# A change to a kernel

A Trainium2 kernel in raw Bass. Each change is traced through the code before it is run; then its result is given, and at the end why.

## The inputs

From the reference program:

~~~python
D_MODEL = 1024
BATCH = 1
SEQ = 512
DEPTH = 2
HEAD_DIM = 64
EPS = 1e-6
NEG_INF = -1e30
A_HEADS = 8
A_BRANCHES = ((128, 1), (512, 4), (2048, 16))
T5_BUCKETS = 32
T5_MAX_DIST = 1024
B_HEADS = 8
B_Q_RANK = 768
B_KV_RANK = 256
B_NOPE = 64
B_ROPE = 32
B_V = 64
ROPE_BASE = 10000.0
ATTN_BLOCK = 128
C_GROUPS = 8
C_GROUP_W = 64
C_CHUNK = 128
C_WIDTH = C_GROUPS * C_GROUP_W
D_HEADS = 8
GRID_W = 64
NA_ROWS = 8
NA_COLS = 16
FFN_HIDDEN = -(-8 * D_MODEL // (3 * 256)) * 256
A_WIDTH = A_HEADS * HEAD_DIM
D_WIDTH = D_HEADS * HEAD_DIM
EVEN_IN = 3 * A_WIDTH + B_Q_RANK + B_KV_RANK + B_ROPE
EVEN_MIX = A_WIDTH + B_HEADS * B_V
ODD_IN = 2 * C_WIDTH + 3 * D_WIDTH
ODD_MIX = C_WIDTH + D_WIDTH
N_EVEN = (DEPTH + 1) // 2
N_ODD = DEPTH // 2
DEPTH_2 = 1
HEAD_SIZE = 64
D_RWKV = D_MODEL
N_HEADS_RWKV = D_RWKV // HEAD_SIZE
DECAY_RANK = 64
AAA_RANK = 64
GATE_RANK = 128
VRES_RANK = 32
D_CONV = D_MODEL
CONV_WIDTH = 31
D_FF = 4 * D_MODEL
RMS_EPS = 1e-6
LN_EPS = 1e-5
DEPTH_3 = 1
def setup_inputs(seed=0):
    out = dict(first_inputs(seed))
    for name, value in second_inputs(seed + 1).items():
        if name != "x":
            out[name + "_2"] = value
    for name, value in third_inputs(seed + 2).items():
        if name != "x":
            out[name + "_3"] = value
    return out
def setup_inputs(seed=0):
    import zlib
    import numpy as np
    out = dict(_drawn_inputs(seed))
    spreads = {}
    factors = {'w_decay_up_2': 5.265,
     'k_k_2': 2.712,
     'gn_gain_2': 4.637,
     'gn_bias_2': 8.0,
     'conv_b_2': 8.0,
     'conv_ln_gain_2': 4.426,
     'conv_ln_bias_2': 8.0,
     'rel_bias_3': 6.65,
     'norm_mix_g_3': 3.576,
     'm_conv_w_3': 3.237,
     'm_conv_b_3': 200.0,
     'm_norm_g_3': 27.861,
     'da_lambda_3': 8.0,
     'da_norm_g_3': 25.915,
     'norm_ffn_g_3': 4.461,
     'ffn_conv_b_3': 4.79,
     'norm_ple_g_3': 200.0,
     'w_ple_gate_3': 28.744,
     'norm_final_g_3': 24.369,
     'p_3': 8.0,
     'w_ple_3': 8.0}
    for name, (base, spread) in spreads.items():
        noise = np.random.default_rng([zlib.crc32(name.encode()), seed]).standard_normal(out[name].shape)
        drawn = base * np.exp(spread * noise) if base else spread * noise
        out[name] = __import__('jax').numpy.asarray(drawn.astype(out[name].dtype))
    for name, factor in factors.items():
        out[name] = (out[name] * factor).astype(out[name].dtype)
    return out
~~~

## The kernel

This version passes the check below. Parts that the changes do not touch are left out, as marked.

~~~python
import math
from contextlib import ExitStack
import numpy as np
import concourse.bass as bass
from concourse import mybir
F32 = mybir.dt.float32
F32R = mybir.dt.float32r
ACT = mybir.ActivationFunctionType
ALU = mybir.AluOpType
AX = mybir.AxisListType.X
P = 128
S = 512
ST = S // P
D = 1024
DT = D // P
# ... lines 16 to 25 left out
LINE = 16
# ... lines 27 to 29 left out
class Count:
    def __init__(self, nc, ctx, name, step=1, credit=8):
        self.sem = ctx.enter_context(nc.semaphore(name))
        self.step, self.credit = step, credit
        self.base = credit * step
    def done(self, n):
        return (n + 1) * self.step + self.base
    def freed(self, n, depth):
        return (n + 1 - depth) * self.step + self.base
# ... lines 39 to 86 left out
SQ = dict(ident=0, ones=1, flip=2, headones=3)
# ... lines 88 to 99 left out
def build(nc, a, out, scratch, stop=None):
    top = ExitStack()
    with top:
        counts = []
        def sem(name, step=1, credit=0):
            counts.append(Count(nc, top, name, step, credit))
            return counts[-1]
        def sb(ctx, name, shape):
            got = ctx.enter_context(nc.sbuf_tensor(name, shape, F32, allow_name_mangling=True))
            if 0 < math.prod(shape[1:]) % LINE <= LINE // 2:
                ctx.enter_context(nc.sbuf_tensor(name + "_end", [P, LINE // 2], F32, allow_name_mangling=True))
            return got
        def sb_both(ctx, name, shape):
            with nc.sbuf_tensor(name + "_cut", shape, F32R, allow_name_mangling=True) as seen:
# ... lines 114 to 147 left out
        pturned = sem("pturned", credit=8)
        pcopied = sem("pcopied", credit=8)
        mixed = sem("mixed", credit=8)
        outdone = sem("outdone", credit=8)
        copied_act, copied_dve = pcopied, weighed
        tail_lo, early_lo, half_cut = weighed, pcopied, mixed
        consts_made = sem("consts_made")
        pool_did = sem("pool_did")
        ada_here = sem("ada_here", 16)
        ada_prod = sem("ada_prod")
        ada_sum = sem("ada_sum")
        ada_red = sem("ada_red")
        ada_pick = sem("ada_pick")
        both_sq = sem("both_sq")
        both_sum = sem("both_sum")
        shaped = sem("shaped")
        joined_sums = sem("joined_sums")
        mq = {n: sem("mq_" + n, 16 if n == "table" else 1) for n in ("table", "sq", "sum", "lo", "stat", "root", "ready", "kpe")}
        gated = sem("gated")
        mp = {n: sem("mp_" + n, 16 if n in ("stored", "rows", "last_rows", "band") else 1) for n in
              ("hi", "lo", "made", "took", "pre", "log", "e4", "stored", "conv", "rows", "last_rows", "band", "bcol_t")}
        en = {n: sem("en_" + n) for n in ("turned", "p_t", "ple", "rounded", "cut", "stat", "root", "scaled", "sg", "sig", "xdone", "sq", "sum", "y", "col", "rcol",
                                          "out_act", "out_dve")}
        mx = {n: sem("mx_" + n, 16 if n in ("spilled", "back") else 1) for n in ("both", "stat", "root", "shaped", "hi", "lo", "rounded", "cut", "act", "dve", "glu", "prod", "own", "zsum", "mean",
                                          "centered", "sq", "sqsum", "var", "scaled", "silu", "xr", "lo_in", "partsum", "spilled", "lo_act", "back")}
        rk = {n: sem("rk_" + n) for n in ("kk", "k2", "rks", "keysq", "keysum", "ss", "rn", "made", "spread", "bonsum", "bon", "ba", "ba_took",
                                          "ab", "ab_sb", "yinit", "ka", "mk_took", "tr", "tr_sb", "c", "p", "p_sb", "yy", "y", "w", "w_sb",
                                          "u", "u_sb", "h", "h_sb", "y_out", "yc", "ysq", "var", "rstd", "yn", "turn", "out", "fin")}
        mg = dict(words=mq["table"], root=mq["root"], wt=en["turned"], wt_took=mp["took"], sub=mx["centered"], vn=en["scaled"], mixed=mixed,
                  gated=gated, turned=turned)
        factor_spread, factor_turned, factor_copied = en["sum"], en["p_t"], en["ple"]
        with nc.Block() as block:
            @block.sync
            def _(sp):
# ... lines 182 to 187 stand in the diff
        ring, ring_cut = sb_both(top, "ring", [P, 2, SLAB])
        ring_hi_f, ring_hi = sb_both(top, "ring_hi", [P, 2, SLAB])
# ... lines 190 to 204 stand in the diff
        def projection(n, load, dmas=1):
            plan.append(dict(n=n, load=load, dmas=dmas, at=len(plan), s0=0, split=True, fresh=False, words=SLAB))
            return plan[-1]
        def follow(*fresh, plainly=(), from_zero=()):
            at = 0
            for g in plan:
                at = 0 if any(g is z for z in from_zero) else at
                g["s0"], at = at % 2, at + g["n"]
                g["split"] = not any(g is q for q in plainly)
                g["fresh"] = any(g is q for q in fresh)
        def plain(w, kt, c0, cols, k0=0):
            def load(sp, slot):
                return [sp.dma_start(slot[:, 0:kt * cols].rearrange("p (k c) -> p k c", k=kt),
                                     w[k0 * P:(k0 + kt) * P, c0:c0 + cols].rearrange("(k p) c -> p k c", p=P))]
            return load
        def listed(slabs):
            return projection(len(slabs), lambda sp, slot, j: slabs[j](sp, slot))
        def paired(w, n, width, second, c0=0):
            def load(sp, slot, j):
                v = slot[:, 0:DT * 512].rearrange("p (k c) -> p k c", k=DT)
                return [sp.dma_start(v[:, :, 256 * s:256 * s + 256],
                                     w[:, bass.ds(j * 256 + c0 + s * second, 256)].rearrange("(k p) c -> p k c", p=P)) for s in range(2)]
            return projection(n, load, dmas=2)
        def first_steps(g, steps, led, half0=0):
            g["steps"], g["led"], g["half0"] = steps, led, half0
        def issue(sp, g, j, idx):
            last = g["load"](sp, ring[:, idx[1], :], j, idx[1]) if g.get("by_slot") else g["load"](sp, ring[:, idx[1], :], j)
            for d in last:
                d.then_inc(weights_here[idx[1]].sem, 16)
        def run_ahead(sp, g, used, between=None):
            if g["at"] + 1 < len(plan) and g.get("ahead", True):
                nxt = plan[g["at"] + 1]
# ... lines 237 to 242 left out
        def tail_on_act(act, n, gain, both=None):
# ... lines 244 to 256 left out
        def tail_on_pool(pool, both=None):
# ... lines 258 to 270 left out
        def root_on_act(act, eps_col=0):
            act.wait_ge(summed.sem, summed.done(0))
            act.activation(r_row, bank[7][:], ACT.Sqrt, bias=eps[:, eps_col:eps_col + 1], scale=1.0 / D)
            act.activation(r_col[:], bank[6][:, 0:ST], ACT.Sqrt, bias=eps[:, eps_col:eps_col + 1], scale=1.0 / D).then_inc(rooted.sem, 1)
# ... lines 275 to 281 left out
        def project(g, lo, hi=None, src=None, cut_here=(), scalar=None, vector=None, kts=None, group=1, tiles=None, mode="ch", cols=None,
# ... lines 283 to 524 left out
            def reciprocals(dve):
                dve.wait_ge(rooted.sem, rooted.done(0))
                dve.reciprocal(r_col[:], r_col[:])
# ... lines 528 to 706 left out
            def part_on_act(act, i, n):
                if n == 0:
                    act.activation(k_hi(i), k_pair(i), ACT.Copy).then_inc(rounded.sem, 1)
                else:
                    act.activation(in_tiles(q_hi(i)), backward(q_pair(i)), ACT.Copy, scale=scale).then_inc(rounded.sem, 1)
            def part_on_dve(dve, i, n, past=0):
                dve.wait_ge(rounded.sem, rounded.done(past + i * 2 + n))
                if n == 0:
                    dve.tensor_tensor(k_lo(i), k_pair(i), k_hi(i).bitcast(F32), ALU.subtract)
                else:
                    dve.scalar_tensor_tensor(in_tiles(q_lo(i)), backward(q_pair(i)), scale, in_tiles(q_hi(i)).bitcast(F32), ALU.mult, ALU.subtract).then_inc(staged.sem, 1)
            return dict(parts=(q_hi, k_hi, q_lo, k_lo), act=part_on_act, dve=part_on_dve, n=2)
        def wide_operands(parts, q_pair, k_pair, scale):
            q_hi, k_hi = (lambda i, b=b: b[0:96, i % 2 * 2:i % 2 * 2 + 2, :] for b in parts[0:2])
            q_lo, k_lo = (lambda i, b=b: b[0:96, 2 * i:2 * i + 2, :] for b in parts[2:4])
            def part_on_act(act, i, n):
                if n == 0:
                    act.activation(k_hi(i), k_pair(i), ACT.Copy).then_inc(rounded.sem, 1)
                else:
                    act.activation(q_hi(i), q_pair(i), ACT.Copy, scale=scale).then_inc(rounded.sem, 1)
            def part_on_dve(dve, i, n):
                dve.wait_ge(rounded.sem, rounded.done(i * 2 + n))
                if n == 0:
                    dve.tensor_tensor(k_lo(i), k_pair(i), k_hi(i).bitcast(F32), ALU.subtract)
                else:
                    dve.scalar_tensor_tensor(q_lo(i), q_pair(i), scale, q_hi(i).bitcast(F32), ALU.mult, ALU.subtract).then_inc(staged.sem, 1)
            return dict(parts=(q_hi, k_hi, q_lo, k_lo), act=part_on_act, dve=part_on_dve, n=2)
        def pair_attention(ops, v_of, out_of, probs, probs_t, factor, biased=None, band=None, staged_first=False, beneath=None, each_pair=None,
                           act_extra=None, dve_extra=None, band_here=None, masked=None):
            PAIRS, B = 4, 4
            N = PAIRS * B
            q_hi, k_hi, q_lo, k_lo = ops["parts"]
# ... lines 739 to 747 stand in the diff
                        def score(s):
                            i, b = divmod(s, B)
                            if b == 0:
                                pe.wait_ge(staged.sem, staged.done(i))
                            own = slice(b * P, (b + 1) * P)
                            terms = ((q_hi, k_hi), (q_lo, k_hi), (q_hi, k_lo))
                            if band is not None:
                                pe.wait_ge(scores_left.sem, scores_left.freed(2 * s + 1, 4))
                                for n, (q, k) in enumerate(terms):
                                    for m, hp in enumerate(heads):
                                        last = nc.tensor.matmul(sc_ps[(2 * s + m) % 4][:], q(i)[hp, own], k(i)[hp, :], start=n == 0, stop=n == 2)
                                        if n == 2:
                                            last.then_inc(scored.sem, 1)
                                return
                            for m in range(2):
                                pe.wait_ge(scores_left.sem, scores_left.freed(2 * s + m, 4))
                                for n, (q, k) in enumerate(terms):
                                    last = nc.tensor.matmul(sc_ps[(2 * s + m) % 4][:], q(i)[:, m, own], k(i)[:, m, :], start=n == 0, stop=n == 2)
                                last.then_inc(scored.sem, 1)
                        def turn(s):
                            for m, copied in enumerate((copied_act, copied_dve)):
# ... lines 769 to 775 stand in the diff
                            if b == 0 and i >= 1:
                                pe.wait_ge(factor_copied.sem, factor_copied.done(i - 1))
                            if b == 0 and i >= 2:
                                pe.wait_ge(outdone.sem, outdone.done(i - 2))
                            pe.wait_ge(copied_act.sem, copied_act.done(s))
                            pe.wait_ge(copied_dve.sem, copied_dve.done(s))
                            for t in range(ST):
                                for m, hp in enumerate(heads):
                                    last = nc.tensor.matmul(o_ps[i % 2][hp, b * P:(b + 1) * P], v_of(i, m, t), probs_t[:, (2 * s + m) % 4, t * P:(t + 1) * P],
                                                            start=t == 0, stop=t == ST - 1)
                            last.then_inc(mixed.sem, 1)
                        def turn_factor(i):
                            pe.wait_ge(factor_spread.sem, factor_spread.done(i))
                            if i >= 1:
                                pe.wait_ge(outdone.sem, outdone.done(i - 1))
                            for b in range(B):
                                last = nc.tensor.transpose(o_ps[(i + 1) % 2][:, b * P:(b + 1) * P], spread[:, b * P:(b + 1) * P], ident)
                            last.then_inc(factor_turned.sem, 1)
                        score(0)
                        score(1)
                        for s in range(N):
                            turn(s)
                            if s + 2 < N:
                                score(s + 2)
                            if s > 0:
                                mix(s - 1)
                                if s % B == 0:
                                    turn_factor(s // B - 1)
                        mix(N - 1)
                        turn_factor(PAIRS - 1)
                    @block.vector
                    def _(dve):
                        def peak(s):
                            i, b = divmod(s, B)
                            for m in range(2):
                                u = 2 * s + m
                                c = u % 4
                                dve.wait_ge(scored.sem, scored.done(u))
                                dve.wait_ge(exped.sem, exped.freed(u, 4))
                                if band_here and b == 0 and m == 0:
                                    band_here(dve, i)
                                if band is not None:
                                    w0 = (3 - b) * P
                                    dve.tensor_tensor_reduce(biased[:, c, :], sc_ps[c][:], band(i, m)[:, w0:w0 + S], -1.0, 3.0e38,
                                                             ALU.add, ALU.min, negmax[:, c:c + 1]).then_inc(maxed.sem, 1)
                                else:
                                    dve.tensor_reduce(negmax[:, c:c + 1], sc_ps[c][:], AX, ALU.max, negate=True).then_inc(maxed.sem, 1)
# ... lines 823 to 829 stand in the diff
                                dve.wait_ge(factor_turned.sem, factor_turned.done(i - 1))
                            dve.reciprocal(recip[:], den[:, i % 2, :])
                            dve.drain()
                            dve.tensor_copy(spread[:].rearrange("p (u c) -> p u c", c=64), recip[:].unsqueeze(2).broadcast_to([P, 2 * B, 64])).then_inc(factor_spread.sem, 1)
                        def finish(i):
                            dve.wait_ge(mixed.sem, mixed.done(B * i + B - 1))
                            dve.wait_ge(factor_copied.sem, factor_copied.done(i))
                            if band is not None:
                                dve.tensor_tensor(in_tiles(out_of(i)), backward(o_ps[i % 2][:]), backward(factor[:, i % 2, :]), ALU.mult).then_inc(outdone.sem, 1)
                                return
                            dve.tensor_tensor(out_of(i), o_ps[i % 2][:], factor[:, i % 2, :], ALU.mult).then_inc(outdone.sem, 1)
                        if not staged_first:
                            for n in range(2):
                                ops["dve"](dve, 0, n)
                        peak(0)
                        peak(1)
                        for s in range(N):
                            i, b = divmod(s, B)
                            if b == 0 and i > 0:
                                spread_factor(i - 1)
                            copy(s)
                            if s + 2 < N:
                                peak(s + 2)
                            if b < 2 and i + 1 < PAIRS:
                                ops["dve"](dve, i + 1, b)
                            if b == 1 and i + 1 < PAIRS and each_pair:
                                each_pair(dve, i + 1)
                                dve.drain()
                            if b == 1 and i > 0:
                                finish(i - 1)
                            if dve_extra:
                                for u in (2 * b, 2 * b + 1):
                                    dve_extra(dve, i, u)
                        spread_factor(PAIRS - 1)
                        finish(PAIRS - 1)
                    @block.scalar
                    def _(act):
                        def expo(s):
                            i, b = divmod(s, B)
                            for m in range(2):
                                u = 2 * s + m
                                c = u % 4
                                act.wait_ge(maxed.sem, maxed.done(u))
                                act.wait_ge(pturned.sem, pturned.freed(u, 4))
                                act.activation(probs[:, c, :], biased[:, c, :] if band is not None else sc_ps[c][:], ACT.Exp, bias=negmax[:, c:c + 1],
                                               scale=1.0 if band is None else -1.0, accum_out=den[:, i % 2, 2 * b + m:2 * b + m + 1]).then_inc(exped.sem, 1)
# ... lines 876 to 882 stand in the diff
                                act.wait_ge(outdone.sem, outdone.done(i - 2))
                            act.activation(factor[:, i % 2, :], o_ps[(i + 1) % 2][:], ACT.Copy).then_inc(factor_copied.sem, 1)
                        if not staged_first:
                            for n in range(2):
                                ops["act"](act, 0, n)
                        expo(0)
                        expo(1)
                        for s in range(N):
                            i, b = divmod(s, B)
                            copy(s)
                            if b < 2 and i + 1 < PAIRS:
                                if i >= 1 and b == 0:
                                    act.wait_ge(scored.sem, scored.done(2 * B * i - 1))
                                ops["act"](act, i + 1, b)
                            if s + 2 < N:
                                expo(s + 2)
                            if b == 0 and i > 0:
                                copy_factor(i - 1)
                            if act_extra:
                                for u in (2 * b, 2 * b + 1):
                                    act_extra(act, i, u)
                        copy_factor(PAIRS - 1)
                    if beneath:
                        @block.sync
                        def _(sp):
                            beneath(sp)
                    if masked:
                        @block.gpsimd
                        def _(pool):
                            masked(pool)
                for c in (scored, maxed, exped, pturned):
                    c.advance(2 * N)
                for c in (copied_act, copied_dve, mixed):
# ... lines 916 to 919 left out
        def causal_attention(pairs, v_of, vdim, store, band, ops, at, beneath, last_band, act_extra, dve_extra):
            U, AHEAD = 8, 2
            with ExitStack() as ctx:
                probs, probs_t, biased = at
                q_hi, k_hi, q_lo, k_lo = ops["parts"]
                heads = [slice(0, 64), slice(64, 128)]
                negmax, den, recip = sb(ctx, "negmax", [P, 2]), sb(ctx, "den", [P, U]), sb(ctx, "recip", [P, U])
                sc_ps, pt_ps, o_ps = bank[0:2] + bank[6:8], bank[2:4], bank[4:6]
# ... lines 928 to 938 left out
                with nc.Block() as block:
                    @block.tensor
                    def _(pe):
                        def score(i, b):
# ... lines 943 to 945 left out
                            pe.wait_ge(maxed.sem, maxed.freed(i * U + 2 * b + 1, 4))
                            for n, (q, k) in enumerate(((q_hi, k_hi), (q_lo, k_hi), (q_hi, k_lo))):
                                for m, hp in enumerate(heads):
                                    last = nc.tensor.matmul(sc_ps[(2 * b + m) % 4][:, 0:keys(2 * b)], q(i)[hp, own], k(i)[hp, 0:keys(2 * b)], start=n == 0, stop=n == 2)
                                    if n == 2:
                                        last.then_inc(scored.sem, 1)
                        def turn(i, u):
                            pe.wait_ge(exped.sem, exped.done(i * U + u))
                            pe.wait_ge(pcopied.sem, pcopied.freed(i * U + u, 2))
                            for t in range(keys(u) // P):
                                last = nc.tensor.transpose(pt_ps[u % 2][:, t * P:(t + 1) * P], probs[:, u % 4, t * P:(t + 1) * P], ident)
                            last.then_inc(pturned.sem, 1)
                        def mix(i, u):
                            pe.wait_ge(pcopied.sem, pcopied.done(i * U + u))
                            pe.wait_ge(outdone.sem, outdone.freed(i * U + u, 2))
                            for t in range(keys(u) // P):
                                last = nc.tensor.matmul(o_ps[u % 2][:, 0:vdim], probs_t[:, u % 2, t * P:(t + 1) * P], v_of(i, u, t),
# ... lines 963 to 977 left out
                    def _(dve):
                        def peak(i, u):
                            b = u % 2
                            dve.wait_ge(scored.sem, scored.done(i * U + u))
                            dve.wait_ge(exped.sem, exped.freed(i * U + u, 2))
# ... lines 983 to 985 left out
                            dve.tensor_tensor_reduce(biased[:, b, 0:keys(u)], sc_ps[u % 4][:, 0:keys(u)], band(i)[:, w0:w0 + keys(u)], -1.0, 3.0e38,
                                                     ALU.add, ALU.min, negmax[:, b:b + 1]).then_inc(maxed.sem, 1)
                        def finish(i, u):
# ... lines 989 to 991 left out
                            store(dve, i, u, o_ps[u % 2], recip[:, u:u + 1]).then_inc(outdone.sem, 1)
# ... lines 993 to 1008 left out
                    def _(act):
                        def expo(i, u):
                            b = u % 2
                            act.wait_ge(maxed.sem, maxed.done(i * U + u))
                            act.wait_ge(pturned.sem, pturned.freed(i * U + u, 4))
                            act.activation(probs[:, u % 4, 0:keys(u)], biased[:, b, 0:keys(u)], ACT.Exp,
                                           bias=negmax[:, b:b + 1], scale=-1.0, accum_out=den[:, u:u + 1]).then_inc(exped.sem, 1)
                        def copy(i, u):
                            act.wait_ge(pturned.sem, pturned.done(i * U + u))
                            act.wait_ge(mixed.sem, mixed.freed(i * U + u, 2))
                            act.activation(probs_t[:, u % 2, 0:keys(u)], pt_ps[u % 2][:, 0:keys(u)], ACT.Copy).then_inc(pcopied.sem, 1)
# ... lines 1020 to 1038 left out
                for c in (scored, maxed, exped, pturned, pcopied, mixed, outdone):
# ... lines 1040 to 1135 left out
        with ExitStack() as ctx:
# ... lines 1137 to 1143 left out
            with nc.Block() as block:
# ... lines 1145 to 1167 left out
                def _(pe):
                    pe.wait_ge(loaded.sem, loaded.done(1))
                    for k in range(DT):
                        if k == 4:
                            pe.wait_ge(mx["back"].sem, mx["back"].done(0))
                        for t in range(ST):
                            last = nc.tensor.transpose(bank[k][:, t * P:(t + 1) * P], xtok[:, t, k * P:(k + 1) * P], ident)
                        last.then_inc(turned.sem, 1)
                    pe.wait_ge(padded.sem, padded.done(5))
                    for n, (c0, heads) in enumerate(((0, 8), (0, 8), (8, 4), (8, 4))):
                        pe.wait_ge(dve_took.sem, dve_took.done(n))
                        nc.tensor.matmul(bank[n][0:heads, :], table[:, c0:c0 + heads], onehot[:, n // 2, n % 2 * S:n % 2 * S + S],
                                         start=True, stop=True).then_inc(turned.sem, 1)
                @block.vector
                def _(dve):
# ... lines 1183 to 1190 left out
                    for n, heads in enumerate((8, 8, 4, 4)):
                        dve.wait_ge(turned.sem, turned.done(DT + n))
                        cols = slice(n % 2 * S, n % 2 * S + S)
                        dve.tensor_tensor(toep[0:heads, n // 2, cols], bank[n][0:heads, :], mask8[0:heads, n // 2, cols],
# ... lines 1195 to 1211 left out
                def _(pool):
                    for c, v in enumerate((EPS, LN_EPS, GN_EPS, EPS * EPS)):
                        pool.memset(eps[:, c:c + 1], v)
# ... lines 1215 to 1229 left out
        def cut_beneath(g, tiles, tiles_at, pieces_at, after=None):
# ... lines 1231 to 1265 left out
        def ending(gain):
# ... lines 1267 to 1283 left out
            with ExitStack() as ctx:
                p_t, ple, sg, otok = sb(ctx, "p_t", [P, 2, S]), sb(ctx, "ple", [P, DT, S]), sb(ctx, "sg3", [P, DT, S]), sb(ctx, "otok", [P, ST, D])
                sq_last = work[:, 0, :]
                with nc.Block() as block:
# ... lines 1288 to 1297 left out
                    def _(pe):
# ... lines 1299 to 1302 left out
                        for k in P_TILES:
                            for t in range(ST):
                                last = nc.tensor.transpose(tile_of(k)[:, t * P:(t + 1) * P], p_tok[:, t, k * P:(k + 1) * P], ident)
# ... lines 1306 to 1327 left out
                        for n, q in enumerate(OUT):
# ... lines 1329 to 1340 left out
                            for i in range(4):
# ... lines 1342 to 1344 left out
                                last = nc.tensor.transpose(tile_of(q)[:, i * P:(i + 1) * P], sg[:, k, t * P:(t + 1) * P], ident)
                            last.then_inc(tile_done.sem, 1)
                    @block.scalar
                    def _(act):
# ... lines 1349 to 1354 left out
                        act.activation(r_row, bank[6][:], ACT.Sqrt, bias=eps[:, 0:1], scale=1.0 / D).then_inc(en["root"].sem, 1)
# ... lines 1356 to 1375 left out
                        act.activation(r_col[:], bank[7][:, 0:ST], ACT.Sqrt, bias=eps[:, 0:1], scale=1.0 / D).then_inc(en["rcol"].sem, 1)
                        until(act, "rcol", 1)
                        for n in range(1, 2 * ST, 2):
                            t = n % ST
                            act.wait_ge(tile_done.sem, tile_done.done(2 * DT + n))
                            act.activation(otok[:, t, n // ST * S:n // ST * S + S], tile_of(OUT[n])[:], ACT.Copy, scale=r_col[:, t:t + 1]).then_inc(en["out_act"].sem, 1)
                    @block.vector
                    def _(dve):
# ... lines 1384 to 1409 left out
                        dve.reciprocal(r_col[:], r_col[:])
                        dve.drain().then_inc(en["rcol"].sem, 1)
                        for n in range(0, 2 * ST, 2):
                            t = n % ST
                            dve.wait_ge(tile_done.sem, tile_done.done(2 * DT + n))
                            dve.tensor_scalar(otok[:, t, n // ST * S:n // ST * S + S], tile_of(OUT[n])[:], r_col[:, t:t + 1], None, ALU.mult).then_inc(en["out_dve"].sem, 1)
# ... lines 1416 to 1422 left out
        def heads_to_channels(t, ss, factor, take, first=None, then=None, pe_first=None):
            with nc.Block() as block:
                @block.scalar
                def _(act):
                    act.drain()
                    act.activation(ss[:], ss[:], ACT.Sqrt, bias=eps[:, 0:1], scale=1.0 / P).then_inc(rooted.sem, 1)
# ... lines 1429 to 1457 left out
                def _(pe):
                    if pe_first:
                        pe_first(pe)
                    for k in range(4):
                        half = act_half if k % 2 else dve_half
                        pe.wait_ge(half.sem, half.done(k // 2))
                        for u in range(ST):
                            last = nc.tensor.transpose(bank[k][:, u * P:(u + 1) * P], t[:, u, k * P:(k + 1) * P], ident)
# ... lines 1466 to 1476 left out
        def mlstm(conv, rows, tri, bcol, cum, mv, o_tok, loads, ss, dump):
            MHD = 128
            with ExitStack() as ctx:
                wexp, probs, probs_t = (h_hi_f[:, c:c + 2, :] for c in (0, 2, 4))
                negmax, den, floor = sb(ctx, "m_negmax", [P, 2]), sb(ctx, "m_den", [P, ST]), sb(ctx, "m_floor", [P, ST])
                absden = sb(ctx, "m_absden", [P, ST])
                sc_ps, pt_ps, o_ps = bank[0:2] + bank[6:8], bank[2:4], bank[4:6]
# ... lines 1484 to 1494 left out
                with nc.Block() as block:
                    @block.tensor
                    def _(pe):
                        def score(i, u):
                            pe.wait_ge(weighed.sem, weighed.freed(i * ST + u, 4))
                            nc.tensor.matmul(sc_ps[u][:, 0:keys(u)], conv[i][:, u * P:(u + 1) * P], conv[4 + i][:, 0:keys(u)], start=True, stop=True).then_inc(scored.sem, 1)
                        def turn(i, u):
                            pe.wait_ge(weighed.sem, weighed.done(i * ST + u))
                            pe.wait_ge(pcopied.sem, pcopied.freed(i * ST + u, 2))
                            for t in range(u + 1):
                                last = nc.tensor.transpose(pt_ps[u % 2][:, t * P:(t + 1) * P], probs[:, u % 2, t * P:(t + 1) * P], ident)
                            last.then_inc(pturned.sem, 1)
                        def mix(i, u):
                            pe.wait_ge(pcopied.sem, pcopied.done(i * ST + u))
                            pe.wait_ge(outdone.sem, outdone.freed(i * ST + u, 2))
                            for t in range(u + 1):
                                last = nc.tensor.matmul(o_ps[u % 2][:, 0:MHD], probs_t[:, u % 2, t * P:(t + 1) * P], mv[:, t, bass.ds(i * MHD, MHD)],
# ... lines 1512 to 1520 left out
                        for t in range(ST):
                            last = nc.tensor.transpose(bank[5][:, t * MH:(t + 1) * MH], cum[:, t * P:(t + 1) * P], ident[0:MH, 0:MH])
# ... lines 1523 to 1527 left out
                    def _(dve):
                        def peak(i, u):
                            b = u % 2
                            dve.wait_ge(exped.sem, exped.freed(i * ST + u, 2))
# ... lines 1532 to 1535 left out
                        def weigh(i, u):
# ... lines 1537 to 1539 left out
                            dve.wait_ge(pturned.sem, pturned.freed(i * ST + u, 2))
                            dve.scalar_tensor_tensor(probs[:, b, 0:keys(u)], sc_ps[u][:, 0:keys(u)], MHD ** -0.5, wexp[:, b, 0:keys(u)], ALU.mult, ALU.mult,
# ... lines 1542 to 1550 left out
                        def finish(i, u):
                            c = slice(u, u + 1)
                            dve.wait_ge(mixed.sem, mixed.done(i * ST + u))
                            dve.tensor_scalar(o_tok[:, u, bass.ds(i * MHD, MHD)], o_ps[u % 2][:, 0:MHD], absden[:, c], None, ALU.mult).then_inc(outdone.sem, 1)
# ... lines 1555 to 1573 left out
                    def _(act):
                        def expo(i, u):
                            b = u % 2
                            act.wait_ge(maxed.sem, maxed.done(i * ST + u))
                            act.wait_ge(weighed.sem, weighed.freed(i * ST + u, 2))
                            act.activation(floor[:, u:u + 1], floor[:, u:u + 1], ACT.Exp)
                            act.activation(wexp[:, b, 0:keys(u)], rows[i][u], ACT.Exp, bias=negmax[:, b:b + 1]).then_inc(exped.sem, 1)
                        def copy(i, u):
                            act.wait_ge(pturned.sem, pturned.done(i * ST + u))
                            act.wait_ge(mixed.sem, mixed.freed(i * ST + u, 2))
                            act.activation(probs_t[:, u % 2, 0:keys(u)], pt_ps[u % 2][:, 0:keys(u)], ACT.Copy).then_inc(pcopied.sem, 1)
# ... lines 1585 to 1598 left out
                        act.activation(dump[:, 0:1], eps[:, 0:1], ACT.Sqrt)
# ... lines 1600 to 1613 left out
                for c in (scored, maxed, exped, weighed, pturned, pcopied, mixed, outdone, pool_did):
# ... lines 1615 to 1621 left out
        def rwkv(rkv, a_t, ld, gate):
# ... lines 1623 to 1629 left out
            with ExitStack() as ctx:
# ... lines 1631 to 1652 left out
                heads = [slice(0, 64), slice(64, 128)]
# ... lines 1654 to 1686 left out
                both = (ident[0:64, 0:64], ident[64:128, 64:128])
                eye8 = mask("eye")
                with nc.Block() as block:
                    @block.tensor
                    def _(pe):
                        def products(to, cts, lhs, rhs, at=0):
                            for j, ct in enumerate(cts):
                                for n, hp in enumerate(heads):
# ... lines 1695 to 1697 left out
                        def level_products(g, l, lhs, rhs, odd):
                            moving, to = level_cols(rhs, l, odd), level_sum(g, l, not odd)
                            own = LCH // (4 << l)
                            for j, ct in enumerate(half[g]):
                                for hp in heads:
                                    last = nc.tensor.matmul(to[hp, j * own:(j + 1) * own, :], lhs[hp, ct, :], moving[hp, ct, :, :], start=True, stop=True)
                            return last
                        def sums(to, cts, *pairs, at=0):
                            for j, ct in enumerate(cts):
                                for q, (lhs, rhs) in enumerate(pairs):
                                    for hp in heads:
# ... lines 1709 to 1711 left out
                        def with_r_and_a(g, lhs, t):
                            for j in range(4):
                                ct = 4 * g + j
                                for hp in heads:
# ... lines 1716 to 1925 left out
                    def _(act):
# ... lines 1927 to 1935 left out
                        def log_table():
                            act.activation(r_col[:, 0:1], ones[:, 0:1], ACT.Ln)
# ... lines 1938 to 1946 left out
                        def logs(t):
                            until(act, "var", t)
                            act.activation(var[:], var[:], ACT.Ln, bias=eps[:, 2:3], scale=1.0 / HD)
# ... lines 1950 to 2076 left out
        def down(g, hidden, hidden_cut, hidden_hi, tail, lead=None):
            HT = FF1 // P
            with ExitStack() as ctx:
                more = ctx.enter_context(nc.sbuf_tensor("hidden_hi2", [P, 11, S], F32R, allow_name_mangling=True))
# ... lines 2081 to 2093 left out
        def modulation(ctx):
# ... lines 2095 to 2100 left out
            def multiply(act, c):
                act.wait_ge(ada_here.sem, ada_here.done(c))
                for k in range(DT):
                    act.activation(ada_w[:, k, :], ada_w[:, k, :], ACT.Copy, scale=c_act[:, k:k + 1]).then_inc(ada_prod.sem, 1)
# ... lines 2105 to 2118 left out
            def pick(dve, c, ps):
                dve.drain()
                dve.wait_ge(ada_red.sem, ada_red.done(c))
                for m in range(4):
                    last = dve.scalar_tensor_tensor(work[:, 2, m * P:(m + 1) * P], ps[:, m * P:(m + 1) * P], 1.0, ident, ALU.mult, ALU.mult,
                                                    accum_out=mod[:, 4 * c + m:4 * c + m + 1])
                last.then_inc(ada_pick.sem, 1)
            return ada_w, fetch, multiply, add_up, reduce, pick
        def mixing_front(z, gl, rkv, lo, keep, r_final, ld, a_t):
# ... lines 2128 to 2181 left out
            with nc.Block() as block:
# ... lines 2183 to 2238 left out
                def _(act):
# ... lines 2240 to 2252 left out
                    act.activation(r_both, stat[1][:], ACT.Sqrt, bias=eps[:, 3:4], scale=1.0 / D).then_inc(mx["root"].sem, 1)
                    until(act, "stat", 1)
                    act.activation(r_final, stat[0][:], ACT.Sqrt, bias=eps[:, 0:1], scale=1.0 / D).then_inc(mx["root"].sem, 1)
                    for k in range(DT):
                        until(act, "shaped", k)
                        act.activation(h_hi[:, k, :], h[:, k, :], ACT.Identity, bias=mod[:, k:k + 1]).then_inc(mx["hi"].sem, 1)
                    round_slab(1)
                    for q, (sl, m, kind, t) in enumerate(tiles):
# ... lines 2261 to 2292 left out
                        if q == VAR_AT:
                            until(act, "stat", 3)
                            act.activation(row, stat[1][:], ACT.Sqrt, bias=eps[:, 1:2], scale=1.0 / D).then_inc(mx["var"].sem, 1)
# ... lines 2296 to 2298 left out
                def _(dve):
# ... lines 2300 to 2328 left out
                    dve.scalar_tensor_tensor(sum_both, sum_x, EPS, sum_fx, ALU.mult, ALU.add).then_inc(mx["both"].sem, 1)
                    dve.tensor_tensor(mod[:], mod[:], vec("ada_b", 0, 48), ALU.add)
# ... lines 2331 to 2333 left out
                    dve.scalar_tensor_tensor(gain_m, mod[:, 8:16], 1.0, vec("norm_mix_2", 0, DT), ALU.add, ALU.mult)
                    dve.scalar_tensor_tensor(gain_f, mod[:, 32:40], 1.0, vec("norm_ffn_2", 0, DT), ALU.add, ALU.mult)
# ... lines 2336 to 2341 left out
                    for k in range(DT + 1):
                        if k < DT:
                            dve.scalar_tensor_tensor(h[:, k, :], x[:, k, :], gain_fm[:, k:k + 1], r_both, ALU.mult, ALU.mult).then_inc(mx["shaped"].sem, 1)
                        if k > 0:
                            until(dve, "hi", k - 1)
                            dve.scalar_tensor_tensor(h_cut[:, k - 1, :], h[:, k - 1, :], mod[:, k - 1:k], h_hi[:, k - 1, :].bitcast(F32),
# ... lines 2348 to 2429 left out
        def gated_ffn(g_gu, g_down, tail, with_modulation=False):
            with ExitStack() as ctx:
                hidden, hidden_cut = sb_both(ctx, "hidden", [P, FF1 // P, S])
                hidden_hi = ctx.enter_context(nc.sbuf_tensor("hidden_hi", [P, 8, S], F32R, allow_name_mangling=True))
# ... lines 2434 to 2457 left out
                def gu_act(act, j):
                    if j == 0:
                        act.activation(c_act[:], vec("c", 0, DT), ACT.Silu)
# ... lines 2461 to 2536 left out
        with lay0:
            q_b_hi, k_b_hi = (ring_hi[:, out_slot, c:c + 4 * S].rearrange("p (k s) -> p k s", k=4) for c in (0, 4 * S))
            ops_b = wide_operands((q_b_hi, k_b_hi, h_cut, h_hi), lambda i: q_b[:, 2 * i:2 * i + 2, :], lambda i: k_b[:, 2 * i:2 * i + 2, :], 96 ** -0.5)
            with ExitStack() as ctx:
# ... lines 2541 to 2575 left out
                def keep_v(act, j, m, ps, n, s):
# ... lines 2577 to 2579 left out
                    to, col = (v_a, r_col) if j == 4 else (v_b, rkv_col)
                    return act.activation(to[:, m, :], ps[:], ACT.Copy, scale=col[:, m:m + 1])
                def c_on_act(act, j):
# ... lines 2583 to 2589 left out
                    if j == 3:
                        until(act, "stat", 0)
                        act.activation(rq[:], bank[1][:], ACT.Sqrt, bias=eps[:, 0:1], scale=1.0 / 768)
                        act.activation(rkv[:], bank[2][:], ACT.Sqrt, bias=eps[:, 0:1], scale=1.0 / 256)
                        act.activation(rkv_col[:], bank[3][:, 0:ST], ACT.Sqrt, bias=eps[:, 0:1], scale=1.0 / 256).then_inc(mq["root"].sem, 1)
# ... lines 2595 to 2695 left out
        with ExitStack() as lay1:
# ... lines 2697 to 2701 left out
            near = lay1.enter_context(ExitStack())
# ... lines 2703 to 2705 left out
            with ExitStack() as ctx:
# ... lines 2707 to 2715 left out
                def keep_od(act, j, m, ps, n, s):
                    if j == 0:
                        return act.activation(u_c[:, m, :], ps[:], ACT.Gelu_apprx_tanh, scale=r_col[:, m:m + 1])
                    if j == 1:
                        return act.activation(v_c[:, m, :], ps[:], ACT.Gelu_apprx_tanh, scale=r_col[:, m:m + 1], accum_out=mean[:, m:m + 1])
                    return act.activation(v_d[:, m, :], ps[:], ACT.Copy, scale=r_col[:, m:m + 1])
# ... lines 2722 to 2726 left out
                def bands_of(sp, heads):
                    for hd in heads:
# ... lines 2729 to 2732 left out
                def turn_weights(pe, j):
                    if j == 3:
                        until(pe, "words", 1)
                        for g in range(8):
                            last = nc.tensor.transpose(bank[6 + g // 4][:, g % 4 * P:g % 4 * P + P], w_s[:, g, :], ident)
# ... lines 2738 to 2742 left out
                def gating_on_act(act, j):
                    if j == 3:
# ... lines 2745 to 2751 left out
                        act.activation(var, var, ACT.Sqrt, bias=eps[:, 0:1], scale=1.0 / S).then_inc(mg["root"].sem, 1)
# ... lines 2753 to 2767 left out
                def mix_and_turn(pe):
# ... lines 2769 to 2773 left out
                            last.then_inc(mg["mixed"].sem, 1)
                    pe.wait_ge(act_took.sem, act_took.done(11))
                    for k in range(4):
                        until(pe, "gated", k)
                        for t in range(ST):
                            last = nc.tensor.transpose(bank[k][:, t * P:(t + 1) * P], o_tok[:, t, k * P:(k + 1) * P], ident)
# ... lines 2780 to 2833 left out
        with ExitStack() as blk2:
            with ExitStack() as lay2:
# ... lines 2836 to 2849 left out
                def add_modulated(dve, j, m, ps, n, s):
                    if n == 0:
                        dve.wait_ge(mx["back"].sem, mx["back"].done(DT - 1))
                    return dve.scalar_tensor_tensor(x[:, n, :], ps[:], mod[:, 16 + n:17 + n], x[:, n, :], ALU.mult, ALU.add)
                def squares_on_act(act):
                    for k in range(DT):
# ... lines 2856 to 2860 left out
                        if k == DT - 2:
                            act.activation(r_col[:, 0:1], eps[:, 0:1], ACT.Sqrt)
                    act.wait_ge(summed.sem, summed.done(0))
                    act.activation(r_row, bank[0][:], ACT.Sqrt, bias=eps[:, 0:1], scale=1.0 / D)
# ... lines 2865 to 2886 left out
            with ExitStack() as ctx:
# ... lines 2888 to 2893 left out
                def add_shift(dve, k):
                    last = dve.scalar_tensor_tensor(h[:, k, :], r_row, mod[:, 24 + k:25 + k], h[:, k, :], ALU.mult, ALU.add)
# ... lines 2896 to 2903 left out
                def add_result(dve, j, m, ps, n, s):
                    dve.scalar_tensor_tensor(ps[:], ps[:], mod[:, 40 + n:41 + n], r_square, ALU.mult, ALU.mult)
# ... lines 2906 to 2916 left out
        with ExitStack() as lay3:
            (hm, hm_cut), (hd_t, hd_cut) = sb_both(lay3, "hm", [P, MH, S]), sb_both(lay3, "hd", [P, MH, S])
            r_keep = sb(lay3, "r_keep", [P, S])
            with ExitStack() as mid:
# ... lines 2921 to 2923 left out
                with ExitStack() as ctx:
# ... lines 2925 to 2930 left out
                    wg_hi = ctx.enter_context(nc.sbuf_tensor("w_if_hi", [P, DT, 36], F32R, allow_name_mangling=True))
# ... lines 2932 to 2959 left out
                    def keep3(act, j, m, ps, n, s):
# ... lines 2961 to 2966 left out
                        return act.activation((mv if j == 2 else dv)[:, m, :], ps[:], ACT.Copy, scale=r_col[:, m:m + 1])
# ... lines 2968 to 3083 left out
                with ExitStack() as ctx:
# ... lines 3085 to 3096 left out
                    def head_squares(act, i, u):
                        n = i * 8 + u
                        if n == 31:
                            act.drain()
                            act.activation(dump[:, 0:1], eps[:, 0:1], ACT.Sqrt)
# ... lines 3102 to 3126 left out
                    def root_final(eng):
                        if eng is nc.scalar:
                            eng.wait_ge(summed.sem, summed.done(0))
                            eng.activation(s_one[:], bank[4][:], ACT.Sqrt, bias=eps[:, 0:1], scale=1.0 / D)
# ... lines 3131 to 3148 left out
            branch_hi = lay3.enter_context(nc.sbuf_tensor("branch_hi", [P, DT, S], F32R, allow_name_mangling=True))
# ... lines 3150 to 3187 left out
        with ExitStack() as ctx:
            HT = FF1 // P
            hidden, hidden_cut = sb_both(ctx, "hidden3", [P, HT, S])
            hidden_hi = ctx.enter_context(nc.sbuf_tensor("hidden_hi", [P, 8, S], F32R, allow_name_mangling=True))
            up = ctx.enter_context(ExitStack())
# ... lines 3193 to 3267 left out
~~~

## The check

Each version is built for the chip and then run in the instruction-level simulator with its race detector on. The run must end, and the outputs must be finite and agree with the reference within bounds. A version can fail by a data race, a semaphore race, a deadlock, NaN or inf, wrong values, a read of memory that it has not written, or a refusal by the build. The simulator fills memory that was never written with NaN and refuses most reads of bytes that still belong to an earlier tile. The race detector takes semaphore waits and drains, with what follows from them, as order. Queue order serves between TensorE's matmuls and transposes, except in the row-tile case below; on another engine it does not order a compute instruction's write after an earlier compute instruction's read, whatever the distance. It also counts as data races, when nothing orders them, two engines on one PSUM bank and 32-partition quadrant, reads included; two matmuls from different row tiles of one tiling mode into one bank and quadrant; and two Pool instructions in which different Q7 cores both read or both write the same 16 partitions, the cores being counted from each operand's start partition. A wait on an engine's compute instruction covers its earlier compute instructions. Most reads of SBUF or PSUM bytes last written under another tensor's name are refused, padding included.

## Change 1, to the kernel above

~~~diff
--- before.py
+++ after.py
@@ -182,6 +182,9 @@
                 for c in counts:
                     if c.base:
                         sp.sem_inc(c.sem, c.base)
+        mod, c_act = sb(top, "mod", [P, 48]), sb(top, "c_act", [P, DT])
+        r_col = sb(top, "r_col", [P, ST])
+        eps = sb(top, "eps", [P, 4])
         x = sb(top, "x", [P, DT, S])
         h, h_cut = sb_both(top, "h", [P, DT, S])
         h_hi_f, h_hi = sb_both(top, "h_hi", [P, DT, S])
@@ -190,15 +193,13 @@
         pool_words = ring_hi_f[:].rearrange("p s c -> p (s c)")
         work = sb(top, "work", [P, 4, S])
         sqsum, r_row = work[:, 2, :], work[:, 3, :]
-        r_col = sb(top, "r_col", [P, ST])
         squares = sb(top, "squares", [P, NTOP, P])
         vecs = sb(top, "vecs", [P, NVEC])
-        eps = sb(top, "eps", [P, 4])
-        mod, c_act = sb(top, "mod", [P, 48]), sb(top, "c_act", [P, DT])
         gains = sb(top, "gains", [P, 4, DT])
         gain_m, gain_f, gain_fm, gain_23 = (gains[:, n, :] for n in range(4))
         ident, ones, headones = (squares[:, SQ[n], :] for n in ("ident", "ones", "headones"))
-        bank = [top.enter_context(nc.psum_tensor(f"bank{i}", [P, S], F32)) for i in range(8)]
+        banks = top.enter_context(nc.psum_tensor("bank", [P, 8, S], F32))
+        bank = [banks[:, i, :] for i in range(8)]
         def vec(name, k=0, n=1):
             return vecs[:, VOFF[name] + k:VOFF[name] + k + n] if isinstance(k, int) else vecs[:, bass.ds(k + VOFF[name], n)]
         plan = []
@@ -739,9 +740,15 @@
             with ExitStack() as ctx:
                 negmax, den, recip = sb(ctx, "negmax", [P, 4]), sb(ctx, "den", [P, 2, 2 * B]), sb(ctx, "recip", [P, 2 * B])
                 spread = sb(ctx, "spread_factor", [P, S])
-                sc_ps, pt_ps, o_ps = bank[0:2] + bank[6:8], bank[2:4], bank[4:6]
+                sc_ps, o_ps = bank[0:2] + bank[6:8], bank[4:6]
                 scores_left = maxed if band is not None else exped
                 heads = [slice(0, 64), slice(64, 128)]
+                def turned_half(m, r):
+                    return banks[:, 2 + r, m * (S // 2):(m + 1) * (S // 2)].rearrange("p (t q) -> p t q", q=64)
+                def turned_rows(m):
+                    return banks[:, 2:4, m * (S // 2):(m + 1) * (S // 2)].rearrange("p r (t q) -> p t r q", q=64)
+                def by_halves(v):
+                    return v.rearrange("p (t r q) -> p t r q", r=2, q=64)
                 with nc.Block() as block:
                     @block.tensor
                     def _(pe):
@@ -769,7 +776,8 @@
                                 pe.wait_ge(exped.sem, exped.done(2 * s + m))
                                 pe.wait_ge(copied.sem, copied.freed(s, 1))
                                 for t in range(ST):
-                                    last = nc.tensor.transpose(pt_ps[m][:, t * P:(t + 1) * P], probs[:, (2 * s + m) % 4, t * P:(t + 1) * P], ident)
+                                    for r, qp in enumerate(heads):
+                                        last = nc.tensor.transpose(turned_half(m, r)[:, t, :], probs[qp, (2 * s + m) % 4, t * P:(t + 1) * P], ident[qp, qp])
                                 last.then_inc(pturned.sem, 1)
                         def mix(s):
                             i, b = divmod(s, B)
@@ -823,7 +831,7 @@
                         def copy(s):
                             dve.wait_ge(pturned.sem, pturned.done(2 * s + 1))
                             dve.wait_ge(mixed.sem, mixed.freed(s, 2))
-                            dve.tensor_copy(probs_t[:, (2 * s + 1) % 4, :], pt_ps[1][:]).then_inc(copied_dve.sem, 1)
+                            dve.tensor_copy(by_halves(probs_t[:, (2 * s + 1) % 4, :]), turned_rows(1)).then_inc(copied_dve.sem, 1)
                         def spread_factor(i):
                             dve.wait_ge(exped.sem, exped.done(2 * B * i + 2 * B - 1))
                             if i >= 1:
@@ -876,7 +884,7 @@
                         def copy(s):
                             act.wait_ge(pturned.sem, pturned.done(2 * s))
                             act.wait_ge(mixed.sem, mixed.freed(s, 2))
-                            act.activation(probs_t[:, 2 * s % 4, :], pt_ps[0][:], ACT.Copy).then_inc(copied_act.sem, 1)
+                            act.activation(by_halves(probs_t[:, 2 * s % 4, :]), turned_rows(0), ACT.Copy).then_inc(copied_act.sem, 1)
                         def copy_factor(i):
                             act.wait_ge(factor_turned.sem, factor_turned.done(i))
                             if i >= 2:
~~~

### Trace

1. The hunks, in order.
 - Hunk 1 and the first part of hunk 2: `mod`, `c_act`, `r_col` and `eps` are allocated before `x` instead of after `work` and `vecs`. Names and shapes are the same.
 - Hunk 2, rest: eight tensors `bank0..7` of `[P, S]` become one `bank` of `[P, 8, S]`, and `bank[i]` becomes the view `banks[:, i, :]`.
 - Hunk 3: `pt_ps` (banks 2 and 3) goes. `turned_half(m, r)` is bank `2 + r`, columns `m*256..m*256+255`, and `turned_rows(m)` is banks 2 and 3 over those columns. `by_halves` views 512 columns of `probs_t` as (4, 2, 64).
 - Hunk 4: each 128-row transpose becomes two 64-row ones, with `ident[qp, qp]`.
 - Hunks 5 and 6: DVE's `copy` reads `turned_rows(1)` and ACT's `copy` reads `turned_rows(0)`. No wait or increment changes.

2. Does the moved storage change what is read? `sb` is called with the same names and shapes, so writers and readers keep their names: `eps` is still written by `pool.memset(eps[:, c:c + 1], v)`, and `mod` by `accum_out=mod[:, ...]`. For padding, 48 % 16 = 0 gives none, while 8 and 4 words get the `_end` tensor as they did before. The set of allocations is unchanged, so the space does not grow.

3. Does one PSUM tensor fit? 8 × 512 × 4 bytes = 16 KiB per partition, which is the whole of PSUM, as eight tensors of 2 KiB were. `bank[i]` starts at byte 2048·i, so every view lies within one bank. Uses such as `bank[n][0:heads, :]` and `bank[0:2] + bank[6:8]` still work on a list of views. Writes and reads now share one tensor name, so no stale-name read appears.

4. Are the new transposes legal and correct? The input `probs[qp, c, t*128:(t+1)*128]` is 64 × 128, the identity is 64 × 64 at the same start partition (0 or 64), and the output is 128 × 64. `rwkv` already forms `ident[64:128, 64:128]`.
 For m = 1, r = 1, t = 3 the output is bank 3, columns 256 + 192 to 511, inside the bank. The copy gives `probs_t` column t·128 + r·64 + q, taken from bank 2 + r at column m·256 + t·64 + q. That is query r·64 + q of key tile t, as `mix` expects in `probs_t[:, ..., t*P:(t+1)*P]`. The values would be right.

5. Do two row tiles meet in one bank? r = 0 reads partitions 0 to 63 and writes only bank 2; r = 1 reads 64 to 127 and writes only bank 3. For both m, bank 2 receives row tile 0 and bank 3 row tile 64. The mapping `2 + r` closes the TensorE conflict inside `turn`.

6. Are the copy operands legal? The source is [128, 4, 2, 64] with steps 64, 512 and 1, three free dimensions across two banks. The Trainium skill says trn2 can read multiple PSUM banks with a single instruction. ACT and DVE may both read PSUM, and each destination is SBUF with 512 elements. No refusal is visible.

7. Who owns banks 2 and 3 now? Before, m = 0 was bank 2 (PE writes, ACT reads) and m = 1 was bank 3 (PE writes, DVE reads), so each copying engine had a bank of its own. Now every m touches both banks on all 128 partitions. Can PE write the m = 1 half while ACT reads the m = 0 half?
 Take s = 0, with `pturned.base` = 8. `turn(0)`, m = 0: eight transposes into banks 2 and 3, columns 0 to 255, the last raising `pturned` to 9. Next comes m = 1: PE waits `exped.done(1)` and `copied_dve.freed(0, 1)`, already met, then writes banks 2 and 3, columns 256 to 511, and raises `pturned` to 10.
 ACT's `copy(0)` waits `pturned.done(0)` = 9 only. It therefore needs none of the m = 1 transposes to have finished.

8. Does another wait order that pair? ACT issues `expo(0)`, `expo(1)`, `copy(0)`. `expo(1)` waits `pturned.freed(2, 4)` = 7 and `freed(3, 4)` = 8, both met by the credit, and `maxed.done(3)`, which follows from `score(1)`, issued on PE before `turn(0)`. None implies `pturned` = 10. `mixed.freed(0, 2)` is met by credit too.
 In the other direction, PE's m = 1 waits name only `exped` and `copied_dve`, never `copied_act` of the same s. So ACT's read and PE's m = 1 writes are unordered.

9. A middle trip, s = 5: ACT's `copy(5)` waits `pturned.done(10)`, the m = 0 increment. The earlier `expo(6)` waited at most for `pturned.freed(13, 4)` = `done(9)`. The m = 1 transposes of s = 5 give `done(11)`, which is covered by `expo(7)`'s second trip, issued after `copy(5)`. The pair is again open. At s = 15 it is the same: `copy(15)` waits `done(30)` while PE may be writing towards `done(31)`.

10. Two more pairs in the same banks.
 ACT's `copy(s)` and DVE's `copy(s)`: DVE waits `pturned.done(2s + 1)`, ACT waits `done(2s)`, and neither waits on the other's copied count. Both read banks 2 and 3 over all quadrants.
 Of the two copied counts, PE's m = 0 of s + 1 waits only for `copied_act.freed(s + 1, 1)`, so DVE may still be reading the m = 1 half of s.

11. Do disjoint columns excuse it? The Trainium skill's PSUM page says that any two different engines among TensorE, ScalarE and VectorE on one bank and 32-partition quadrant collide, disjoint columns and reads against reads included. The check counts the same pairs. Column halves do not separate them.

12. Weighing: storage, shapes and values close. No wait was removed and counts per s are unchanged, so no deadlock follows. The fault is the sharing of banks 2 and 3 among PE, ACT and DVE with waits that were written for one bank per copying engine. Nothing orders the pairs of steps 8 to 10, and the first arises at s = 0 of the first `pair_attention`. The forecast is a data race by PSUM bank conflict, ahead of any comparison of outputs.

Verdict before the run: it fails with a data race (chance of passing: 4 in 100).

### Result

The version failed with a data race.

~~~text
PsumBankConflict: PSUM bank conflict (core 0): Activation READ(bank) and the earlier PE WRITE(bank) both use PSUM bank 2, partitions 0-31, and nothing orders them: the earlier instruction is PE instruction #770 and engine Activation is only synchronized with PE instructions through #763.
Prior Instruction I-1388 :  PE Matmult out=[dt.float32@bank_set+1472:[[4096, 128], [1, 64]]] in=[dt.float32@squares_88_set:[[512, 64], [1, 64]], dt.float32@c_qkv_97_set+896:[[4096, 64], [1, 128]]] start_tensor_calc=True stop_tensor_calc=True is_transpose=True tile_size=(64, 128) tile_position=(0, 0) 
Current Instruction I-2202 : ACT Activation wait:S[mixed]>=7 out=[dt.float32@c_hi_99_set:[[4096, 128], [1, 512]]] in=[dt.float32@bank_set+1024:[[4096, 128], [64, 4], [512, 2], [1, 64]], 0, 1, 0] func=ActivationFunctionType.Copy  update:S[pcopied]++1
~~~

## Trying a fix

Steps 7 and 8 found this. The message pairs ACT's `turned_rows(0)` read at `bank_set+1024` with PE #770, an m = 1, r = 0 transpose at +1472; synchronization through #763 covers only m = 0. With this layout kept, the repair must order all three engines' uses of banks 2 and 3.

~~~diff
--- before.py
+++ after.py
@@ -773,7 +773,8 @@
                                 last.then_inc(scored.sem, 1)
                         def turn(s):
-                            for m, copied in enumerate((copied_act, copied_dve)):
+                            pe.wait_ge(copied_act.sem, copied_act.freed(s, 1))
+                            pe.wait_ge(copied_dve.sem, copied_dve.freed(s, 1))
+                            for m in range(2):
                                 pe.wait_ge(exped.sem, exped.done(2 * s + m))
-                                pe.wait_ge(copied.sem, copied.freed(s, 1))
                                 for t in range(ST):
                                     for r, qp in enumerate(heads):
@@ -831,4 +832,5 @@
                         def copy(s):
                             dve.wait_ge(pturned.sem, pturned.done(2 * s + 1))
+                            dve.wait_ge(copied_act.sem, copied_act.done(s))
                             dve.wait_ge(mixed.sem, mixed.freed(s, 2))
                             dve.tensor_copy(by_halves(probs_t[:, (2 * s + 1) % 4, :]), turned_rows(1)).then_inc(copied_dve.sem, 1)
@@ -883,5 +885,5 @@
                                                scale=1.0 if band is None else -1.0, accum_out=den[:, i % 2, 2 * b + m:2 * b + m + 1]).then_inc(exped.sem, 1)
                         def copy(s):
-                            act.wait_ge(pturned.sem, pturned.done(2 * s))
+                            act.wait_ge(pturned.sem, pturned.done(2 * s + 1))
                             act.wait_ge(mixed.sem, mixed.freed(s, 2))
                             act.activation(by_halves(probs_t[:, 2 * s % 4, :]), turned_rows(0), ACT.Copy).then_inc(copied_act.sem, 1)
~~~

Each trip now runs in one order: both transposed halves, the ACT copy, the DVE copy, then PE's next `turn`. That closes the write-read pairs and the read-read pair. No increment or allocation changes. The new risk is a deadlock: `copy(s)` on DVE now follows ACT's trip s - 1, whose needs among the printed lines end at DVE's trip s - 1, but the callers' extra callbacks are left out. A later fault hidden by the first remains possible; passing is likely. Chance of passing: 86 in 100.

The patched version passed the check.

The run confirms that the patched waits order every use of banks 2 and 3, and that no later fault or deadlock appears; the patched version was not run on a chip. This cures the fault and keeps the whole layout. It gives up the overlap of the two copies, of ACT's copy with PE's `m = 1` half, and of DVE's copy with PE's next `m = 0` half. Each hunk's need was not tested alone. "covers only m = 0" holds within `turn(0)`; PE's earlier instructions are covered too.

## Why change 1 failed

The deciding rule is stated by both the check and the Trainium skill's PSUM page: two engines on one bank and 32-partition quadrant need an order. Before the change each bank had one copying engine, so its own `pturned` and copied counts were enough.

A chip could be harmed too (not run): where such accesses overlap in time, that page reports error `PSUM_COLLISION` and wrong data for colliding reads.

The trace in hindsight. The forecast was right. Steps 7 and 8 decided it, naming the reported pair at `s` = 0; step 11 supplied the rule. Recounted: `pturned.done(0)` = 9, `freed(2, 4)` = 7, `freed(3, 4)` = 8, and for `s` = 5 `freed(13, 4)` = `done(9)`. For `copied_dve`, step 7's `freed(0, 1)` is the base of `weighed`, which is left out. Step 10's two further pairs, ACT against DVE reads and PE's next `m` = 0 against DVE's read, are not named by the message; the patched version orders both, by DVE's wait on `copied_act` and by both copied waits placed before PE's first transpose. The row-tile doubt of step 5 was closed correctly, and the patched version keeps bank `2 + r` per row tile.

To carry over. When a change spreads a PSUM result across banks that several engines copy out, list for each bank and quadrant every engine that touches it, and check that any two uses of it by different engines are ordered, in either direction, reads against reads and disjoint columns included.
